# Hybrid layer of gated recurrence, windowed attention and modulated feed-forward network

A Trainium2 kernel in Tile, and a series of changes to it. Each change is traced through the code, then its result is given.

The kernel walks a flat list `items`; each item streams a weight block by DMA, ScalarE rounds it to `hi`, VectorE forms the remainder `lo`, and TensorE accumulates three products per block into PSUM. `step` issues loads, roundings and remainders a few items ahead, then the matmuls, and `run_posts` evacuates finished banks in the following steps. Generators wrapped in `Side` supply the modulation columns, the recurrence and the attention; `run_sides` advances them where a cost model sees idle time, and `fits` admits them by counting `used` against `room`. Most activations live in the 23 slots of tag `b4`, which receive their tiles at first write. Instructions are issued in code order under `tc.manual_schedule()`, with semaphores derived from the tile accesses.

## The inputs

The reference program's inputs, by name, type and shape:

~~~text
x: float32 [1, 256, 2048]
c: float32 [1, 2048]
ada_w: float32 [1, 2048, 12288]
ada_b: float32 [1, 12288]
norm1_g: float32 [1, 2048]
w_in: float32 [1, 2048, 11264]
b_in: float32 [1, 11264]
conv_w: float32 [1, 4, 2048]
conv_b: float32 [1, 2048]
lru_wa: float32 [1, 16, 128, 128]
lru_ba: float32 [1, 2048]
lru_wx: float32 [1, 16, 128, 128]
lru_bx: float32 [1, 2048]
lru_lambda: float32 [1, 2048]
sinks: float32 [1, 16]
w_lru_out: float32 [1, 2048, 2048]
w_attn_out: float32 [1, 2048, 2048]
w_o: float32 [1, 2048, 2048]
norm2_g: float32 [1, 2048]
w_ffn_in: float32 [1, 2048, 11264]
w_ffn_out: float32 [1, 5632, 2048]
final_g: float32 [2048]
~~~

## The kernel

This version passes the check below.

~~~python
import math
from contextlib import ExitStack
import concourse.bass as bass
import concourse.tile as tile
from concourse import mybir
from concourse.masks import make_identity
from concourse._compat import with_exitstack
F32 = mybir.dt.float32
F32R = mybir.dt.float32r
AF = mybir.ActivationFunctionType
ALU = mybir.AluOpType
AX = mybir.AxisListType
PSUM = bass.MemoryType.PSUM
P = 128
D = 2048
S = 256
NK = D // P
HID = 5632
NH = HID // P
EPS = 1e-6
NEG = -1.0e30
QK = 128 ** -0.5
CH = 1024
V_C, V_N1, V_N2 = 0, 16, 32
V_BIN = 48
V_CW = V_BIN + 88
V_CB = V_CW + 64
V_BA, V_BX, V_LAM = V_CB + 16, V_CB + 32, V_CB + 48
V_ADA = V_CB + 64
V_SINK = V_ADA + 96
NV = V_SINK + 16
SL_U, SL_LG, SL_Q, SL_K, SL_V, SL_GL, SL_GA = 0, 4, 8, 12, 13, 14, 18
ADA_T = (0, 1, 2, 3, 4)
PIECES = ((0, 3), (3, 7), (7, 11), (11, 16))
AHEAD, N_HI, N_LO, N_ADA, N_B4 = 6, 4, 3, 2, 23
SLACK = 1.5
T_PE, T_DVE, T_ACT, T_DMA = 2.62 / 1024, 1.13 / 1024, 0.95 / 1024, 1.46 / 1024
@with_exitstack
def hybrid_layer(
    ctx: ExitStack, tc, vecs, x_t, c_row, ada_t, ada_g, w_in, bv_row, lru_w, w_lru, w_att, w_o,
    w_f1, w_f2a, w_f2b, w_f2c, fg_row, out,
):
    nc = tc.nc
    ctx.enter_context(tc.manual_schedule())
    const = ctx.enter_context(tc.tile_pool(name="const", bufs=1))
    wp = ctx.enter_context(tc.tile_pool(name="wp", bufs=1))
    hp = ctx.enter_context(tc.tile_pool(name="hp", bufs=2))
    bp = ctx.enter_context(tc.tile_pool(name="bp", bufs=N_B4))
    ap_ = ctx.enter_context(tc.tile_pool(name="ap", bufs=1))
    sp = ctx.enter_context(tc.tile_pool(name="sp", bufs=2))
    ps_w = ctx.enter_context(tc.tile_pool(name="ps_w", bufs=4, space=PSUM))
    ps_m = ctx.enter_context(tc.tile_pool(name="ps_m", bufs=4, space=PSUM))
    dp = ctx.enter_context(tc.tile_pool(name="dp", bufs=1, space=bass.MemoryType.DRAM))
    used = {"b4": 0, "m": 0}
    room = {"b4": N_B4 - 1, "m": 4}
    def free(b4=0, m=0):
        used["b4"] -= b4
        used["m"] -= m
    def b4(name, dt=F32, shape=(4, S)):
        used["b4"] += 1
        return bp.tile([P, *shape], dt, tag="b4", name=name)
    def wtile(name):
        return ps_w.tile([P, 2, S], F32, tag="w", name=name)
    def mtile(name):
        used["m"] += 1
        return ps_m.tile([P, 512], F32, tag="m", name=name)
    def f32(ap):
        return ap.bitcast(F32)
    def rows(t):
        return slice(t * P, (t + 1) * P)
    c_ = [b4(f"c{i}", F32, (CH,)) for i in range(2)]
    for i in range(2):
        nc.sync.dma_start(c_[i][0:1, :], c_row[:, i * CH:(i + 1) * CH])
    vec = const.tile([P, NV], F32, name="vec")
    nc.sync.dma_start(vec, vecs)
    def load_x(name):
        ts = []
        for q in range(4):
            t = b4(f"{name}{q}")
            nc.sync.dma_start(t, x_t[:, 4 * q:4 * q + 4, :])
            ts.append(t)
        return ts
    xT = load_x("xT")
    ones = const.tile([P, P], F32, name="ones")
    nc.vector.memset(ones, 1.0)
    cact = const.tile([P, NK], F32, name="cact")
    nc.scalar.activation(cact, vec[:, V_C:V_C + NK], AF.Silu)
    crow = ap_.tile([P, D], F32, tag="pal", name="crow")
    for i in range(4):
        ps = mtile(f"c_ps{i}")
        nc.tensor.matmul(
            ps, lhsT=ones[0:1, :], rhs=c_[i // 2][0:1, (i % 2) * 512:(i % 2 + 1) * 512], start=True, stop=True
        )
        nc.scalar.activation(crow[:, i * 512:(i + 1) * 512], ps, AF.Silu)
    free(b4=2, m=4)
    ident = const.tile([P, P], F32, name="ident")
    make_identity(nc, ident)
    mask = const.tile([P, 256], F32, name="mask")
    nc.vector.memset(mask, 0.0)
    nc.gpsimd.affine_select(
        out=mask[:, 0:P], in_=mask[:, 0:P], compare_op=ALU.is_gt, fill=NEG, base=0,
        pattern=[[1, P]], channel_multiplier=-1,
    )
    nc.gpsimd.affine_select(
        out=mask[:, P:256], in_=mask[:, P:256], compare_op=ALU.is_ge, fill=NEG, base=0,
        pattern=[[-1, P]], channel_multiplier=1,
    )
    eps_t = const.tile([P, 1], F32, name="eps_t")
    nc.vector.memset(eps_t, EPS)
    clock = {"pe": 0.0, "dve": 0.0, "act": 0.0, "dma": 0.0}
    def charge(dve=0.0, act=0.0):
        clock["dve"] = max(clock["dve"], clock["pe"]) + dve
        clock["act"] = max(clock["act"], clock["pe"]) + act
    def load_time(cols):
        clock["dma"] = max(clock["dma"], clock["pe"]) + cols * T_DMA
        return clock["dma"] + 2
    posts = []
    sides = []
    def run_posts():
        for g in list(posts):
            try:
                charge(*next(g))
            except StopIteration:
                posts.remove(g)
    class Side:
        def __init__(self, gen, most=1):
            self.gen, self.most = gen, most
            self.cost = next(gen)
        def fits(self):
            c = self.cost
            return all(n == 0 or used[k] + n <= room[k] for k, n in zip(("b4", "m"), c[2:4])) and (len(c) < 5 or c[4]())
        def advance(self, force=False):
            if self.cost is None or not (force or self.fits()):
                return False
            charge(*self.cost[:2])
            self.cost = next(self.gen, None)
            return True
        def finish(self):
            while self.cost is not None:
                if not self.advance():
                    clock["pe"] += 1
    def run_sides(end):
        for s in sides:
            for _ in range(s.most):
                if s.cost is None:
                    break
                if max(clock["dve"], clock["pe"]) + s.cost[0] > end + SLACK:
                    if s.fits():
                        return
                    break
                if max(clock["act"], clock["pe"]) + s.cost[1] > end + SLACK or not s.advance():
                    break
    items = []
    live = {}
    at = {"load": 0, "hi": 0, "lo": 0}
    def do_load(i):
        src, cols = items[i][0], items[i][1]
        raw = wp.tile([P, CH], F32, tag="raw", name=f"raw{i}", bufs=AHEAD - 1)
        nc.sync.dma_start(raw[:, :cols], src)
        live[i] = [raw, None, None, load_time(cols)]
    def do_hi(i):
        cols, keep = items[i][1], items[i][4]
        if keep:
            hi = b4(f"hi{i}", F32R, (CH,))
        else:
            hi = wp.tile([P, CH], F32R, tag="hi", name=f"hi{i}", bufs=N_HI)
        nc.scalar.copy(hi[:, :cols], live[i][0][:, :cols])
        clock["act"] = max(clock["act"], live[i][3])
        charge(0, cols * T_ACT)
        live[i][1], live[i][3] = hi, clock["act"]
    def do_lo(i):
        cols, keep = items[i][1], items[i][4]
        if keep:
            lo = b4(f"lo{i}", F32R, (CH,))
        else:
            lo = wp.tile([P, CH], F32R, tag="lo", name=f"lo{i}", bufs=N_LO)
        raw, hi = live[i][0], live[i][1]
        nc.vector.tensor_tensor(lo[:, :cols], raw[:, :cols], f32(hi[:, :cols]), op=ALU.subtract)
        clock["dve"] = max(clock["dve"], live[i][3])
        charge(cols * T_DVE, 0)
        live[i][2], live[i][3] = lo, clock["dve"]
        live[i][0] = None
    def upto(what, fn, n):
        while at[what] < min(n, len(items)):
            fn(at[what])
            at[what] += 1
    def step(i):
        _, cols, mm, post, _, weight = items[i]
        run_posts()
        upto("load", do_load, i + AHEAD)
        upto("hi", do_hi, i + N_HI)
        upto("lo", do_lo, i + N_LO)
        _, hi, lo, t = live.pop(i)
        clock["pe"] = max(clock["pe"], t)
        end = clock["pe"] + cols * T_PE * weight
        mm(hi, lo)
        run_sides(end)
        clock["pe"] = end
        if post is not None:
            posts.append(post())
    def mm3(ps, l, r, start, stop):
        (lh, ll), (rh, rl) = l, r
        nc.tensor.matmul(ps, lhsT=lh, rhs=rh, start=start, stop=False, skip_group_check=True)
        nc.tensor.matmul(ps, lhsT=lh, rhs=rl, start=False, stop=False, skip_group_check=True)
        nc.tensor.matmul(ps, lhsT=ll, rhs=rh, start=False, stop=stop, skip_group_check=True)
    def add_slab(slab, name, act, k0, k1, post, in_rows=False, before=None):
        banks = []
        def products(a, b):
            def go(hi, lo):
                if a == k0:
                    if before is not None:
                        before()
                    banks.extend(wtile(f"{name}_{k0}_{i}") for i in range(2))
                for kt in range(a, b):
                    first, last = kt == k0, kt == k1 - 1
                    ah, al = act(kt)
                    c0 = (kt - a) * 512
                    if in_rows:
                        w = (hi[:, c0:c0 + 512], lo[:, c0:c0 + 512])
                        for t in range(2):
                            mm3(
                                banks[t].rearrange("p j n -> p (j n)"), (ah[:, rows(t)], al[:, rows(t)]), w, first, last
                            )
                    else:
                        for f in range(4):
                            cs = slice(c0 + f * P, c0 + (f + 1) * P)
                            mm3(
                                banks[f // 2][:, f % 2, :], (hi[:, cs], lo[:, cs]), (ah, al), first and f % 2 == 0, last
                            )
            return go
        for a in range(k0, k1, 2):
            b = min(a + 2, k1)
            items.append((
                slab[:, a * 512:b * 512], (b - a) * 512, products(a, b), (lambda: post(banks)) if b == k1 else None,
                False, 1,
            ))
    modc = const.tile([P, 6, NK], F32, name="modc")
    def ada_cols(todo, first=()):
        got = {}
        def fetch(i):
            if i < len(first):
                raws = first[i]
            elif i < len(todo):
                raw = wp.tile([P, D], F32, tag="araw", name=f"aw{todo[i][0]}_{todo[i][1]}", bufs=N_ADA)
                nc.sync.dma_start(raw, ada_t[ADA_T.index(todo[i][0]), todo[i][1]])
                raws = [raw]
            else:
                return
            got[i] = raws, load_time(D)
        yield 0, 0
        for i in range(N_ADA - 1):
            fetch(i)
        for i, (m, kt) in enumerate(todo):
            yield D * T_DVE + 0.1, 0, 0, 0, lambda: got[i][1] < clock["pe"] + 1.5
            fetch(i + N_ADA - 1)
            raws = got.pop(i)[0]
            v = V_ADA + m * NK + kt
            start, dst = vec[:, v:v + 1], modc[:, m, kt:kt + 1]
            n = D // len(raws)
            for j, r in enumerate(raws):
                nc.vector.tensor_tensor_reduce(
                    out=r, in0=r, in1=crow[:, j * n:(j + 1) * n], op0=ALU.mult, op1=ALU.add, scale=1.0,
                    scalar=start, accum_out=dst,
                )
                start = dst
            if m in (1, 4):
                g = (V_N1 if m == 1 else V_N2) + kt
                nc.vector.scalar_tensor_tensor(dst, dst, 1.0, vec[:, g:g + 1], op0=ALU.add, op1=ALU.mult)
            if m == 0:
                yield from modulated(kt)
    h_hi = hp.tile([P, NK, S], F32R, tag="h", name="h_hi")
    h_lo = hp.tile([P, NK, S], F32R, tag="h", name="h_lo")
    def hact(kt):
        while kt not in h_done:
            if not ada.advance():
                clock["pe"] += 1
        return h_hi[:, kt, :], h_lo[:, kt, :]
    normed = {}
    def x_norm(q, rx):
        nc.vector.tensor_tensor(xT[q], xT[q], rx.unsqueeze(1).broadcast_to([P, 4, S]), op=ALU.mult)
        normed[q] = True
    h_done = set()
    def modulated(kt):
        q = kt // 4
        if q not in normed:
            yield 1.13, 0
            x_norm(q, rx)
        yield 0, 0.9
        tj = sp.tile([P, S], F32, tag="t2", name=f"hx{kt}")
        nc.scalar.activation(
            tj, xT[q][:, kt % 4, :], AF.Identity, bias=modc[:, 0, kt:kt + 1], scale=modc[:, 1, kt:kt + 1],
        )
        nc.scalar.copy(h_hi[:, kt, :], tj)
        yield 0.33, 0
        nc.vector.tensor_tensor(h_lo[:, kt, :], tj, f32(h_hi[:, kt, :]), op=ALU.subtract)
        h_done.add(kt)
        if len(h_done) == NK:
            free(b4=4)
    START = [s + g for g in range(4) for s in (SL_U, SL_LG)] + [SL_K, SL_V] + list(range(SL_Q, SL_Q + 4))
    ready = set()
    acc = {}
    def start_post(i, s):
        def post(banks):
            if i == 0:
                acc[s] = b4(f"acc{s}")
            a = acc[s]
            if i > 0:
                for b in range(2):
                    a2 = a[:, 2 * b:2 * b + 2, :]
                    nc.vector.tensor_tensor(a2, banks[b], a2, op=ALU.add)
                yield 1.2, 0
            elif s == SL_V:
                for b in range(2):
                    nc.vector.tensor_tensor(
                        a[:, 2 * b:2 * b + 2, :], banks[b], bvb.rearrange("p (j n) -> p j n", n=S), op=ALU.add
                    )
                yield 1.2, 0
            else:
                for f in range(4):
                    v = V_BIN + 4 * s + f
                    nc.scalar.activation(a[:, f, :], banks[f // 2][:, f % 2, :], AF.Identity, bias=vec[:, v:v + 1])
                yield 0, 1.6
            if i == 0 and s == SL_V:
                free(b4=1)
            if i == len(PIECES) - 1:
                ready.add(s)
        return post
    def piece_ready(i):
        k0, k1 = PIECES[i]
        def before():
            if i == len(PIECES) - 1:
                sides[:0] = mix
        return before
    for i, (k0, k1) in enumerate(PIECES):
        for s in START:
            add_slab(
                w_in[s], f"wi{s}", hact, k0, k1, start_post(i, s), s == SL_V,
                piece_ready(i) if s == START[0] else None,
            )
    items[1], items[2] = items[2], items[1]
    bcs = {}
    def ada_rows():
        got = []
        def fetch(c):
            if c < NK:
                raw = wp.tile([P, D], F32, tag="araw", name=f"ag{c}", bufs=N_ADA)
                nc.sync.dma_start(raw, ada_g[c])
                got.append((raw, load_time(D)))
        yield 0, 0
        fetch(0)
        pa = ap_.tile([P, D], F32, tag="pal", name="pa")
        for kt in range(NK):
            yield D * T_DVE, 0, 0, 0, lambda: got[kt][1] < clock["pe"] + 1.5
            fetch(kt + 1)
            raw = got[kt][0]
            if kt == 0:
                nc.vector.tensor_scalar(pa, raw, cact[:, 0:1], None, op0=ALU.mult)
            else:
                nc.vector.scalar_tensor_tensor(pa, raw, cact[:, kt:kt + 1], pa, op0=ALU.mult, op1=ALU.add)
        for c in range(4):
            yield 0.6, 0
            b = V_ADA + 5 * NK + 4 * c
            dg = sp.tile([P, 4, P], F32, tag="t2", name=f"dg{c}")
            nc.vector.tensor_tensor(
                dg, ident.unsqueeze(1).broadcast_to([P, 4, P]), vec[:, b:b + 4].unsqueeze(2).broadcast_to([P, 4, P]),
                op=ALU.mult,
            )
            yield 0, 0, 0, 1
            pb = mtile(f"pb{c}")
            cs = slice(c * 512, (c + 1) * 512)
            nc.tensor.matmul(pb, lhsT=ones, rhs=pa[:, cs], start=True, stop=False)
            nc.tensor.matmul(pb, lhsT=ones, rhs=dg.rearrange("p j n -> p (j n)"), start=False, stop=True)
            yield 0, 0.55
            nc.scalar.copy(pa[:, cs], pb)
            free(m=1)
        bcs[5] = pa
    nsp = const.tile([P, NK], F32, name="nsp")
    psp = const.tile([P, NK], F32, name="psp")
    def decay(_):
        lam = vec[:, V_LAM:V_LAM + NK]
        e_ = sp.tile([P, NK], F32, tag="sm", name="e_")
        z_ = sp.tile([P, NK], F32, tag="sm2", name="z_")
        w_ = sp.tile([P, NK], F32, tag="sm3", name="w_")
        yield 0.2, 0
        nc.vector.tensor_scalar(e_, lam, -1.0, None, op0=ALU.mult)
        nc.vector.tensor_tensor(z_, e_, lam, op=ALU.max)
        yield 0, 1.5
        nc.scalar.activation(z_, z_, AF.Exp, scale=-1.0)
        yield 1, 0
        nc.vector.tensor_scalar(w_, z_, 2.0, None, op0=ALU.add)
        nc.vector.reciprocal(w_, w_)
        nc.vector.tensor_tensor(z_, z_, w_, op=ALU.mult)
        nc.vector.tensor_tensor(w_, z_, z_, op=ALU.mult)
        nc.vector.memset(nsp, 1.0 / 19.0)
        for n in (17, 15, 13, 11, 9, 7, 5, 3, 1):
            if n in (15, 9, 3):
                yield 1, 0
            nc.vector.tensor_tensor(nsp, nsp, w_, op=ALU.mult)
            nc.vector.tensor_scalar(nsp, nsp, 1.0 / n, None, op0=ALU.add)
        yield 1, 0
        nc.vector.tensor_tensor(nsp, nsp, z_, op=ALU.mult)
        nc.vector.tensor_scalar(e_, e_, 0.0, None, op0=ALU.max)
        nc.vector.scalar_tensor_tensor(psp, nsp, 2.0, e_, op0=ALU.mult, op1=ALU.add)
        nc.vector.tensor_scalar(nsp, psp, -8.0, None, op0=ALU.mult)
        nc.vector.tensor_scalar(psp, psp, 8.0, None, op0=ALU.mult)
        ready.add("decay")
    y_hi, y_lo = {}, {}
    def lru(g):
        yield 0, 0, 4, 0, lambda: {SL_U + g, SL_LG + g, "decay"} <= ready
        u, gate = acc[SL_U + g], acc[SL_LG + g]
        lw = b4(f"lw{g}", F32, (2, 4, P))
        uc, r, ig = b4(f"uc{g}"), b4(f"r{g}"), b4(f"ig{g}")
        nc.sync.dma_start(lw, lru_w[g])
        for j in range(4):
            if j % 2 == 0:
                yield 2.4, 0
            h = 4 * g + j
            cw = lambda k: vec[:, V_CW + 16 * k + h:V_CW + 16 * k + h + 1]
            nc.vector.tensor_scalar(
                uc[:, j, :], u[:, j, :], cw(3), vec[:, V_CB + h:V_CB + h + 1], op0=ALU.mult, op1=ALU.add
            )
            for k in range(3):
                d = 3 - k
                nc.vector.scalar_tensor_tensor(
                    uc[:, j, d:], u[:, j, :S - d], cw(k), uc[:, j, d:], op0=ALU.mult, op1=ALU.add
                )
        waiting = []
        def sigmoids():
            for ps, dst, i, vb in waiting:
                for j in range(2):
                    h = 4 * g + 2 * i + j
                    nc.scalar.activation(dst[:, 2 * i + j, :], ps[:, j, :], AF.Sigmoid, bias=vec[:, vb + h:vb + h + 1])
            waiting.clear()
            free(m=2)
        for i in range(2):
            yield 0, 1.4 * i, 0, 2 * (1 - i)
            if i == 1:
                sigmoids()
            for w, dst, vb in ((0, r, V_BA), (1, ig, V_BX)):
                ps = mtile(f"lr{g}{w}{i}").rearrange("p (j n) -> p j n", n=S)
                for j in range(2):
                    nc.tensor.matmul(
                        ps[:, j, :], lhsT=lw[:, w, 2 * i + j, :], rhs=uc[:, 2 * i + j, :],
                        start=j == 0, stop=True, skip_group_check=True,
                    )
                waiting.append((ps, dst, i, vb))
        free(b4=1)
        yield 0, 1.4
        sigmoids()
        a, b2 = b4(f"a{g}"), u
        yield 1.13, 2.8
        nc.vector.tensor_tensor(ig, ig, uc, op=ALU.mult)
        for j in range(4):
            h = 4 * g + j
            if j == 2:
                yield 0, 2.5
            nc.scalar.activation(a[:, j, :], r[:, j, :], AF.Exp, scale=nsp[:, h:h + 1])
            nc.scalar.activation(r[:, j, :], r[:, j, :], AF.Tanh, scale=psp[:, h:h + 1])
        nc.scalar.activation(b2, a, AF.Square)
        yield 1.13, 0
        nc.vector.scalar_tensor_tensor(b2, b2, 1.0, r, op0=ALU.add, op1=ALU.mult)
        yield 0, 2.3
        nc.scalar.activation(b2, b2, AF.Sqrt)
        yield 1.13, 2.3
        nc.vector.tensor_tensor(ig, ig, b2, op=ALU.mult)
        nc.scalar.activation(gate, gate, AF.Gelu_apprx_tanh)
        yield 2.5, 0
        for j in range(4):
            nc.vector.tensor_tensor_scan(uc[:, j, :], a[:, j, :], ig[:, j, :], 0.0, op0=ALU.mult, op1=ALU.add)
        nc.vector.tensor_tensor(uc, uc, gate, op=ALU.mult)
        free(b4=5)
        yield 0, 1
        yh, yl = b4(f"yh{g}", F32R), b4(f"yl{g}", F32R)
        nc.scalar.copy(yh, uc)
        yield 1.13, 0
        nc.vector.tensor_tensor(yl, uc, f32(yh), op=ALU.subtract)
        free(b4=1)
        y_hi[g], y_lo[g] = yh, yl
    at_hi, at_lo = {}, {}
    def attention(g):
        yield 0, 0, 3, 0, lambda: len(y_hi) == 4
        qT, kT = acc[SL_Q + g], acc[SL_K]
        vt = acc[SL_V].rearrange("p (t a) n -> p t (a n)", t=2)
        oh, ol = b4(f"oh{g}", F32R), b4(f"ol{g}", F32R)
        sink = vec[:, V_SINK + 4 * g:V_SINK + 4 * g + 4]
        for blk in range(2):
            nkeys = P * (blk + 1)
            per = 512 // nkeys
            mk = mask[:, 256 - nkeys:]
            yield 0, 0, 0, blk + 1
            pss = []
            for i in range(4 // per):
                ps = mtile(f"s{g}{blk}{i}").rearrange("p (j n) -> p j n", n=nkeys)
                for j in range(per):
                    nc.tensor.matmul(
                        ps[:, j, :], lhsT=qT[:, i * per + j, blk * P:(blk + 1) * P], rhs=kT[:, g, :nkeys],
                        start=j == 0, stop=True, skip_group_check=True,
                    )
                pss.append(ps)
            yield 0.6 * (blk + 1), 0
            if blk == 1:
                used["b4"] -= 1
            sc = b4(f"sc{g}{blk}", F32, (4, nkeys))
            free(m=blk + 1)
            for i, ps in enumerate(pss):
                nc.vector.scalar_tensor_tensor(
                    sc[:, i * per:(i + 1) * per, :], ps, QK, mk.unsqueeze(1).broadcast_to([P, per, nkeys]),
                    op0=ALU.mult, op1=ALU.add,
                )
            mx = sp.tile([P, 4], F32, tag="mx", name=f"mx{g}{blk}")
            nm = sp.tile([P, 4], F32, tag="nm", name=f"nm{g}{blk}")
            den = sp.tile([P, 4], F32, tag="den", name=f"den{g}{blk}")
            es = sp.tile([P, 4], F32, tag="es", name=f"es{g}{blk}")
            yield 0.6 * (blk + 1) + 0.3, 0
            nc.vector.tensor_reduce(mx, sc, axis=AX.X, op=ALU.max)
            nc.vector.tensor_tensor(mx, mx, sink, op=ALU.max)
            nc.vector.tensor_scalar(nm, mx, -1.0, None, op0=ALU.mult)
            nc.vector.tensor_tensor(es, sink, mx, op=ALU.subtract)
            yield 0, 2.0 + 0.5 * blk
            nc.scalar.activation(es, es, AF.Exp)
            for j in range(4):
                nc.scalar.activation(sc[:, j, :], sc[:, j, :], AF.Exp, bias=nm[:, j:j + 1], accum_out=den[:, j:j + 1])
            yield 0.8 + 0.3 * blk, 0
            nc.vector.tensor_tensor(den, den, es, op=ALU.add)
            nc.vector.reciprocal(den, den)
            for j in range(4):
                nc.vector.tensor_scalar(sc[:, j, :], sc[:, j, :], den[:, j:j + 1], None, op0=ALU.mult)
            yield 0, 0, 0, blk + 1
            pts, pTs = [], []
            for kb in range(blk + 1):
                pt = mtile(f"pt{g}{blk}{kb}")
                for j in range(4):
                    nc.tensor.transpose(pt[:, j * P:(j + 1) * P], sc[:, j, kb * P:(kb + 1) * P], ident)
                pts.append(pt)
            yield 0, 0.55 * (blk + 1)
            for kb in range(blk + 1):
                pT = sp.tile([P, 512], F32, tag="t2", name=f"pT{g}{blk}{kb}")
                nc.scalar.copy(pT, pts[kb])
                pTs.append(pT)
            free(m=blk + 1)
            yield 0, 0, 0, 1
            po = mtile(f"o{g}{blk}")
            for kb in range(blk + 1):
                nc.tensor.matmul(po, lhsT=vt[:, kb, g * P:(g + 1) * P], rhs=pTs[kb], start=kb == 0, stop=kb == blk)
            pov = po.rearrange("p (j n) -> p j n", n=P)
            dst = slice(blk * P, (blk + 1) * P)
            yield 0, 0.55
            nc.scalar.copy(oh[:, :, dst], pov)
            yield 0.6, 0
            nc.vector.tensor_tensor(ol[:, :, dst], pov, f32(oh[:, :, dst]), op=ALU.subtract)
            free(m=1)
        free(b4=2)
        at_hi[g], at_lo[g] = oh, ol
    def mixers(todo):
        for f, g in todo:
            yield from f(g)
    gl, ga, m_hi, m_lo = {}, {}, {}, {}
    def gate_post(s, i, to):
        def post(banks):
            dst = b4(f"gate{s}")
            for f in range(4):
                b = V_BIN + 4 * s + f
                nc.scalar.activation(dst[:, f, :], banks[f // 2][:, f % 2, :], AF.Sigmoid, bias=vec[:, b:b + 1])
            to[i] = dst
            yield 0, 1.8
        return post
    def lru_post(s):
        def post(banks):
            if s == 3:
                free(b4=8)
            for i in range(2):
                a2 = gl[s][:, 2 * i:2 * i + 2, :]
                nc.vector.tensor_tensor(a2, banks[i], a2, op=ALU.mult)
            yield 1.2, 0
        return post
    def att_post(s):
        def post(banks):
            for i in range(2):
                a2 = ga[s][:, 2 * i:2 * i + 2, :]
                nc.vector.tensor_tensor(a2, banks[i], a2, op=ALU.mult)
            yield 1.2, 0
            nc.vector.tensor_tensor(ga[s], ga[s], gl[s], op=ALU.add)
            yield 1.13, 0
            mh = b4(f"mh{s}", F32R)
            nc.scalar.copy(mh, ga[s])
            yield 0, 0.95
            ml = b4(f"ml{s}", F32R)
            nc.vector.tensor_tensor(ml, ga[s], f32(mh), op=ALU.subtract)
            m_hi[s], m_lo[s] = mh, ml
            free(b4=2)
            yield 1.13, 0
        return post
    def force(g):
        return any([m.advance() for m in mix])
    def of(his, los, until=None):
        def act(kt):
            g = kt // 4
            while until is not None and g not in los:
                assert until(g), (used, [x.cost for x in mix])
            while until is None and g not in los:
                run_posts()
            return his[kt // 4][:, kt % 4, :], los[kt // 4][:, kt % 4, :]
        return act
    for i in range(4):
        add_slab(w_in[SL_GL + i], f"wgl{i}", hact, 0, NK, gate_post(SL_GL + i, i, gl))
    yact = of(y_hi, y_lo, lambda g: force(g))
    aact = of(at_hi, at_lo, lambda g: force(g))
    for s in range(4):
        add_slab(w_lru[s], f"wl{s}", yact, 0, NK, lru_post(s))
    for i in range(4):
        add_slab(w_in[SL_GA + i], f"wga{i}", hact, 0, NK, gate_post(SL_GA + i, i, ga))
    for s in range(4):
        add_slab(w_att[s], f"wa{s}", aact, 0, NK, att_post(s))
    x1d = dp.tile([S, D], F32, name="x1d")
    x1T, second = [], {}
    def o_post(s):
        def post(banks):
            if s == 0:
                x1T.extend(load_x("x1T"))
                second["fs"] = b4("fs2")
            if s == 3:
                second["banks"] = banks
                return
            yield 0, 0
            for f in range(4):
                xf = x1T[s][:, f, :]
                nc.vector.scalar_tensor_tensor(
                    xf, banks[f // 2][:, f % 2, :], modc[:, 2, 4 * s + f:4 * s + f + 1], xf,
                    op0=ALU.mult, op1=ALU.add,
                )
            yield 1.3, 0
            sq = b4(f"sq{s}")
            nc.scalar.activation(sq, x1T[s], AF.Square)
            yield 0, 0.95
            nc.vector.tensor_reduce(second["fs"][:, s, :], sq.rearrange("p k s -> p s k"), axis=AX.X, op=ALU.add)
            yield 1.14, 0
        return post
    mact = of(m_hi, m_lo)
    def x_first():
        ada.finish()
    for s in range(4):
        add_slab(w_o[s], f"wo{s}", mact, 0, NK, o_post(s), before=x_first if s == 3 else None)
    def rows_of(s, t):
        pt = mtile(f"ptx{s}{t}")
        for j in range(4):
            nc.tensor.transpose(pt[:, j * P:(j + 1) * P], x1T[s][:, j, rows(t)], ident)
        return pt
    def rows_out(s, t, pt):
        xr = b4(f"xr{s}{t}", F32, (512,))
        nc.scalar.copy(xr, pt)
        nc.sync.dma_start(x1d[rows(t), s * 512:(s + 1) * 512], xr)
        free(b4=1, m=1)
    h2 = {}
    def second_norm():
        sides[:] = [ada_ffn]
        run_posts()
        while posts:
            run_posts()
        banks, fs = second["banks"], second["fs"]
        hh = h2["hi"] = hp.tile([P, NK, S], F32R, tag="h", name="h2_hi")
        hl = h2["lo"] = hp.tile([P, NK, S], F32R, tag="h", name="h2_lo")
        ps = mtile("r2_ps")[:, 0:S]
        for s in range(3):
            nc.tensor.matmul(ps, lhsT=ones, rhs=fs[:, s, :], start=s == 0, stop=False, skip_group_check=True)
        pts = [rows_of(0, 0), rows_of(0, 1)]
        sq = b4("sq3")
        for f in range(4):
            xf = x1T[3][:, f, :]
            nc.vector.scalar_tensor_tensor(
                xf, banks[f // 2][:, f % 2, :], modc[:, 2, 12 + f:13 + f], xf, op0=ALU.mult, op1=ALU.add
            )
            nc.scalar.activation(sq[:, f, :], xf, AF.Square)
        for f in range(4):
            nc.tensor.matmul(ps, lhsT=ones, rhs=sq[:, f, :], start=False, stop=f == 3, skip_group_check=True)
        r2 = b4("r2")[:, 0, :]
        nc.scalar.activation(r2, ps, AF.Sqrt, bias=eps_t, scale=1.0 / D)
        nc.vector.reciprocal(r2, r2)
        free(m=1)
        for t in range(2):
            rows_out(0, t, pts[t])
        for t in range(2):
            rows_out(1, t, rows_of(1, t))
        def scaled(p):
            for kt in (2 * p, 2 * p + 1):
                xk = x1T[kt // 4][:, kt % 4, :]
                nc.vector.scalar_tensor_tensor(xk, xk, modc[:, 4, kt:kt + 1], r2, op0=ALU.mult, op1=ALU.mult)
        def high(p):
            for kt in (2 * p, 2 * p + 1):
                nc.scalar.activation(
                    hh[:, kt, :], x1T[kt // 4][:, kt % 4, :], AF.Identity, bias=modc[:, 3, kt:kt + 1]
                )
        def low(p):
            for kt in (2 * p, 2 * p + 1):
                nc.vector.scalar_tensor_tensor(
                    hl[:, kt, :], x1T[kt // 4][:, kt % 4, :], modc[:, 3, kt:kt + 1], f32(hh[:, kt, :]),
                    op0=ALU.add, op1=ALU.subtract,
                )
        def rest():
            pts = []
            for p in range(NK // 2):
                if p < 4:
                    rows_out(2 + p // 2, p % 2, rows_of(2 + p // 2, p % 2))
                for stage, ahead in ((low, 1), (scaled, 3), (high, 2)):
                    if p + ahead < NK // 2:
                        stage(p + ahead)
                yield 1.33, 1.4
        scaled(0)
        high(0)
        low(0)
        scaled(1)
        high(1)
        scaled(2)
        charge(3.5, 1.6)
        posts.append(rest())
    h2act = lambda kt: (h2["hi"][:, kt, :], h2["lo"][:, kt, :])
    f_hi, f_lo, silu = {}, {}, {}
    def gate_f_post(s):
        def post(banks):
            sg = silu[s] = b4(f"sg{s}")
            for i in range(2):
                nc.scalar.activation(sg[:, 2 * i:2 * i + 2, :], banks[i], AF.Silu)
            yield 0, 1.1
        return post
    def up_f_post(s):
        def post(banks):
            sg = silu.pop(s)
            for i in range(2):
                a2 = sg[:, 2 * i:2 * i + 2, :]
                nc.vector.tensor_tensor(a2, banks[i], a2, op=ALU.mult)
            yield 1.2, 0
            fh = b4(f"fh{s}", F32R)
            nc.scalar.copy(fh, sg)
            yield 0, 0.95
            fl = b4(f"fl{s}", F32R)
            nc.vector.tensor_tensor(fl, sg, f32(fh), op=ALU.subtract)
            f_hi[s], f_lo[s] = fh, fl
            yield 1.13, 0
        return post
    for s in range(11):
        add_slab(w_f1[s], f"fg{s}", h2act, 0, NK, gate_f_post(s), before=second_norm if s == 0 else None)
        add_slab(w_f1[11 + s], f"fu{s}", h2act, 0, NK, up_f_post(s))
    fact = of(f_hi, f_lo)
    fin = {}
    def last_first():
        ada_ffn.finish()
        x2 = fin["x2"] = hp.tile([P, 2, D], F32, tag="h", name="x2")
        fin["fg"] = hp.tile([P, D], F32, tag="h", name="fgb")
        fin["ss"] = const.tile([P, 2, 4], F32, name="ss3")
        for n in range(3):
            for t in range(2):
                pool, tag = ((ps_w, "w"), (ps_m, "m"))[n // 2]
                fin[t, n] = pool.tile([P, 512], F32, tag=tag, name=f"pf{t}{n}")
    def fetch_last():
        yield 0, 0
        nc.sync.dma_start(fin["fg"], fg_row.partition_broadcast(P))
        for t in range(2):
            yield 0, 0
            nc.sync.dma_start(fin["x2"][:, t, :], x1d[rows(t), :])
    def out_products(jobs, t2=(0, 1), hold=None, after=None):
        def go(hi, lo):
            if hold is not None:
                hold.extend((hi, lo, j) for j in jobs)
            if jobs[0][0] == 0 and jobs[0][1] == 0:
                last_first()
                sides.append(Side(fetch_last()))
            for t in t2:
                for kt in sorted({j[0] for j in jobs}):
                    ah, al = fact(kt)
                    mine = [j for j in jobs if j[0] == kt]
                    for k, (l, w) in enumerate(((ah, hi), (ah, lo), (al, hi))):
                        for _, n, c0 in mine:
                            if (t, n) not in fin:
                                fin[t, n] = mtile(f"pl{t}")
                            nc.tensor.matmul(
                                fin[t, n], lhsT=l[:, rows(t)], rhs=w[:, c0:c0 + 512],
                                start=kt == 0 and k == 0, stop=kt == NH - 1 and k == 2,
                            )
            if after is not None:
                after()
        return go
    def residual(t, n):
        x2, ds_ = fin["x2"][:, t, n * 512:(n + 1) * 512], slice(n * 512, (n + 1) * 512)
        y = sp.tile([P, 512], F32, tag="t2", name=f"y{t}{n}")
        nc.vector.tensor_tensor(y, fin[t, n], bcs[5][:, ds_], op=ALU.mult)
        nc.vector.tensor_tensor(x2, y, x2, op=ALU.add)
        yield
        nc.scalar.activation(y, x2, AF.Square, accum_out=fin["ss"][:, t, n:n + 1])
    def first_blocks():
        for n in range(3):
            for t in range(2):
                g = residual(t, n)
                next(g)
                yield 1.2, 0
                next(g, None)
                yield 0, 0.7
        for t in range(2):
            x2 = fin["x2"][:, t, :3 * 512]
            nc.vector.tensor_tensor(x2, x2, fin["fg"][:, :3 * 512], op=ALU.mult)
            yield 1.7, 0
    for kt in range(0, NH, 2):
        for i in range(2):
            items.append((w_f2a[kt + i], CH, out_products([(kt + i, 0, 0), (kt + i, 1, 512)]), None, False, 1))
        items.append((
            w_f2b[kt // 2], CH, out_products([(kt, 2, 0), (kt + 1, 2, 512)]),
            first_blocks if kt == NH - 2 else None, False, 1,
        ))
    N_HOLD = 4
    held = []
    def finish(t):
        for _ in residual(t, 3):
            pass
        st = sp.tile([P, 1], F32, tag="st", name=f"st3{t}")
        nc.vector.tensor_reduce(st, fin["ss"][:, t, :], axis=AX.X, op=ALU.add)
        r = sp.tile([P, 1], F32, tag="r3", name=f"r3{t}")
        nc.scalar.activation(r, st, AF.Sqrt, bias=eps_t, scale=1.0 / D)
        nc.vector.reciprocal(r, r)
        x2, fg, o = fin["x2"][:, t, :], fin["fg"], out[rows(t), :]
        nc.scalar.activation(x2[:, :1024], x2[:, :1024], AF.Copy, scale=r)
        nc.sync.dma_start(o[:, :1024], x2[:, :1024])
        nc.vector.scalar_tensor_tensor(x2[:, 1536:], x2[:, 1536:], r, fg[:, 1536:], op0=ALU.mult, op1=ALU.mult)
        nc.vector.tensor_scalar(x2[:, 1024:1536], x2[:, 1024:1536], r, None, op0=ALU.mult)
        nc.sync.dma_start(o[:, 1024:], x2[:, 1024:])
    def last_rows():
        for hi, lo, j in held:
            out_products([j], (1,))(hi, lo)
    for kt in range(0, NH, 2):
        late = kt >= NH - 2 * N_HOLD
        items.append((
            w_f2c[kt // 2], CH,
            out_products(
                [(kt, 3, 0), (kt + 1, 3, 512)], (0,) if late else (0, 1), held if late else None,
                last_rows if kt == NH - 2 else None,
            ),
            None, late, 0.5 if late else 1,
        ))
    todo = iter([(decay, 0)] + [(f, g) for f in (lru, attention) for g in range(4)])
    mix = [Side(mixers(todo)) for _ in range(2)]
    ada_ffn = Side(ada_rows())
    cols = [(m, kt) for kt in range(NK) for m in (1, 0)] + [(m, kt) for m in (2, 4, 3) for kt in range(NK)]
    first = []
    for i in range(4):
        parts = []
        for j in range(2):
            n = 2 * i + j
            r = wp.tile([P, CH], F32, tag="raw", name=f"af{n}", bufs=AHEAD - 1) if n < 5 else b4(f"af{n}", F32, (CH,))
            nc.sync.dma_start(r, ada_t[ADA_T.index(cols[i][0]), cols[i][1], :, j * CH:(j + 1) * CH])
            parts.append(r)
        first.append(parts)
    upto("load", do_load, AHEAD - 1)
    ada = Side(ada_cols(cols, first), 2)
    sides.append(ada)
    sqx = []
    for q in range(4):
        sq = b4(f"sqx{q}")
        nc.scalar.activation(sq, xT[q], AF.Square)
        sqx.append(sq)
    rx_ps = mtile("rx_ps")[:, 0:S]
    for kt in range(NK):
        nc.tensor.matmul(rx_ps, lhsT=ones, rhs=sqx[kt // 4][:, kt % 4, :], start=kt == 0, stop=kt == NK - 1)
    rx = const.tile([P, S], F32, name="rx")
    nc.scalar.activation(rx, rx_ps, AF.Sqrt, bias=eps_t, scale=1.0 / D)
    free(b4=7, m=1)
    ada.advance(True)
    ada.advance(True)
    nc.vector.reciprocal(rx, rx)
    x_norm(0, rx)
    while 0 not in h_done:
        ada.advance(True)
    upto("hi", do_hi, N_HI - 1)
    while 1 not in h_done:
        ada.advance(True)
    bvb = b4("bvb", F32, (512,))
    nc.sync.dma_start(bvb, bv_row.partition_broadcast(P))
    clock.update(pe=0.0, dve=0.0, act=0.0, dma=0.0)
    for i in range(len(items)):
        step(i)
    finish(0)
    finish(1)
def _layout(i):
    import numpy as np
    f = lambda n: np.asarray(i[n])
    col = lambda v: v.reshape(-1, P).T
    def slabs(w):
        n = w.shape[1] // 512
        return w.reshape(NK, P, n, 512).transpose(2, 1, 0, 3).reshape(n, P, NK * 512)
    def pairs(w):
        return w.reshape(NH // 2, 2, P, 512).transpose(0, 2, 1, 3).reshape(NH // 2, P, CH)
    ada_w, ada_b = f("ada_w")[0], f("ada_b")[0]
    vecs = np.concatenate(
        [col(f("c")[0]), col(f("norm1_g")[0]), col(f("norm2_g")[0]), col(f("b_in")[0])]
        + [col(f("conv_w")[0, k]) for k in range(4)]
        + [col(f("conv_b")[0]), col(f("lru_ba")[0]), col(f("lru_bx")[0]), col(f("lru_lambda")[0]), col(ada_b)]
        + [np.broadcast_to(f("sinks")[0], (P, 16))],
        axis=1,
    )
    a_t = np.stack([ada_w[:, m * D:(m + 1) * D].T.reshape(NK, P, D) for m in ADA_T])
    lru = np.stack([f("lru_wa")[0], f("lru_wx")[0]]).reshape(2, 4, 4, P, P).transpose(1, 3, 0, 2, 4)
    w2 = f("w_ffn_out")[0]
    made = {
        "vecs": vecs, "x_t": f("x")[0].T.reshape(NK, P, S).transpose(1, 0, 2), "c_row": f("c"), "ada_t": a_t, "ada_g": ada_w[:, 5 * D:].reshape(NK, P, D),
        "w_in": slabs(f("w_in")[0]), "bv_row": f("b_in")[0, 6656:7168], "lru_w": lru,
        "w_lru": slabs(f("w_lru_out")[0]), "w_att": slabs(f("w_attn_out")[0]), "w_o": slabs(f("w_o")[0]),
        "w_f1": slabs(f("w_ffn_in")[0]), "w_f2a": w2[:, :CH].reshape(NH, P, CH),
        "w_f2b": pairs(w2[:, CH:CH + 512]), "w_f2c": pairs(w2[:, CH + 512:]),
        "fg_row": f("final_g"),
    }
    return {k: np.ascontiguousarray(v) for k, v in made.items()}
def kernel(**inputs):
    import concourse.bacc as _bacc
    from concourse.bass_utils import run_bass_kernel_spmd as _run
    nc = _bacc.Bacc("TRN2", target_bir_lowering=False, num_devices=1)
    arrays, args = {}, []
    for name, a in _layout(inputs).items():
        arrays[f"in_{name}_dram"] = a
        args.append(
            nc.dram_tensor(f"in_{name}_dram", a.shape, mybir.dt.from_np(a.dtype), kind="ExternalInput").ap()
        )
    args.append(nc.dram_tensor("out_dram", (S, D), F32, kind="ExternalOutput").ap())
    with tile.TileContext(nc) as tc:
        hybrid_layer(tc, *args)
    r = _run(nc, [arrays], core_ids=[0])
    return r.results[0]["out_dram"].reshape(1, S, D)
~~~

## The check

Each version is built for the chip and then run in the instruction-level simulator with its race detector on. The run must end, and the outputs must be finite and agree with the reference within bounds. A version can fail by a data race (a PSUM bank conflict among them), a semaphore race, a deadlock, NaN or inf, wrong values, a read of memory that it has not written, or a refusal by the build. The simulator fills memory that was never written with NaN and refuses most reads of bytes that still belong to an earlier tile. Tile gives a tile its slot at its first write; tiles of one tag take their slots in the order in which the code first writes them, while other ready work may be reordered; a deadlock over slots is found when the kernel is built.

## Change 1, to the kernel above

~~~diff
--- before.py
+++ after.py
@@ -330,6 +330,10 @@
         def before():
             if i == len(PIECES) - 1:
                 sides[:0] = mix
+            for kt in range(k0, k1 if i else 2):
+                while kt not in h_done:
+                    if not ada.advance():
+                        clock["pe"] += 1
         return before
     for i, (k0, k1) in enumerate(PIECES):
         for s in START:
~~~

The hook returned by `piece_ready` now advances `ada` until `h_done` holds the piece's k-tiles, or the first two for the first piece, before the banks are taken. Two things are to be checked: whether `ada.advance()` can always progress inside this loop without `run_posts`, and whether the DVE and ACT work it issues early waits on nothing issued only after it.

The entries of `ada_cols` yield `D * T_DVE + 0.1, 0, 0, 0` and a lambda: no `b4`, no `m`, only `got[i][1] < clock["pe"] + 1.5`. `got[i][1]` is a fixed number and each refusal runs `clock["pe"] += 1`, so the lambda turns true. `modulated` yields pairs, which `fits` never refuses. The first 32 entries of `cols` cover kt 0 to 15, and the hook asks for 3–6, 7–10 and 11–15; 0 and 1 are done in the preamble. No post sets any of these conditions, so the loop ends.

The early work reads or writes `raw`, `crow`, `vec`, `modc`, `xT`, `rx`, `tj`, `h_hi` and `h_lo`; none of it touches PSUM. `fetch(i + N_ADA - 1)` reuses the `araw` slot of entry i-1, whose reduction is already issued. On `nc.sync`, raw i+5 takes the slot of raw i, whose `do_lo` was issued in step i-2. `run_posts` opened the same step, so the previous slab's bank reads also stand ahead. Every wait points backwards.

Verdict: it passes the check.

Result: the version passed the check.

## Change 2, on top of change 1

~~~diff
--- before.py
+++ after.py
@@ -270,11 +270,7 @@
                 yield from modulated(kt)
     h_hi = hp.tile([P, NK, S], F32R, tag="h", name="h_hi")
     h_lo = hp.tile([P, NK, S], F32R, tag="h", name="h_lo")
-    def hact(kt):
-        while kt not in h_done:
-            if not ada.advance():
-                clock["pe"] += 1
-        return h_hi[:, kt, :], h_lo[:, kt, :]
+    hact = lambda kt: (h_hi[:, kt, :], h_lo[:, kt, :])
     normed = {}
     def x_norm(q, rx):
         nc.vector.tensor_tensor(xT[q], xT[q], rx.unsqueeze(1).broadcast_to([P, 4, S]), op=ALU.mult)
@@ -840,6 +836,7 @@
     todo = iter([(decay, 0)] + [(f, g) for f in (lru, attention) for g in range(4)])
     mix = [Side(mixers(todo)) for _ in range(2)]
     ada_ffn = Side(ada_rows())
+    bvb = b4("bvb", F32, (512,))
     cols = [(m, kt) for kt in range(NK) for m in (1, 0)] + [(m, kt) for m in (2, 4, 3) for kt in range(NK)]
     first = []
     for i in range(4):
@@ -851,6 +848,7 @@
             parts.append(r)
         first.append(parts)
     upto("load", do_load, AHEAD - 1)
+    nc.sync.dma_start(bvb, bv_row.partition_broadcast(P))
     ada = Side(ada_cols(cols, first), 2)
     sides.append(ada)
     sqx = []
@@ -873,8 +871,6 @@
     upto("hi", do_hi, N_HI - 1)
     while 1 not in h_done:
         ada.advance(True)
-    bvb = b4("bvb", F32, (512,))
-    nc.sync.dma_start(bvb, bv_row.partition_broadcast(P))
     clock.update(pe=0.0, dve=0.0, act=0.0, dma=0.0)
     for i in range(len(items)):
         step(i)
~~~

The change makes `hact` a plain lookup without its wait loop, and creates and loads `bvb` before the `sqx` tiles are written. Two things are to be checked: whether the `b4` slots suffice with `bvb` written before `sqx0` to `sqx3`, and whether `h_hi` and `h_lo` at each `kt`, including 2, are written in program order before the matmuls that read them.

Besides `c0` and `c1`, the `b4` tiles written up to `sqx3` are four `xT`, `af5` to `af7`, `bvb` and four `sqx`: 14 of 23 in all, so the count suffices. First writes within a tag follow code order, however, so `sqx0` waits for the DMA into `bvb`, which stands on `nc.sync` behind five `do_load` calls. `af0` to `af4` fill the five `raw` slots. Entry (1, 0) releases `af0` and `af1` to raw 0 and 1; raw 2 needs the slot of `af2`. Its reader, entry (0, 0), is issued behind `nc.vector.reciprocal(rx, rx)`, and VectorE is strict FIFO (the Trainium skill, "PSUM — Partial Sum Buffer"). `rx` needs `rx_ps`, `rx_ps` needs `sqx0`, `sqx0` needs `bvb`, and `bvb` stands behind raw 2. The circle is closed.

The lookup holds a second fault. After the swap `items[2]` calls `hact(2)`, while the hook waited only for 0 and 1. `ada` is gated on `got[4][1]` = 5.84 + 5 × 2.92 + 2 = 22.44 with `clock["pe"]` below 9, so `h_hi[:, 2, :]` is read unwritten. The deadlock is found first, at build.

Verdict: it deadlocks.

Result: the version deadlocked.

~~~text
DeadlockException: Deadlock detected!
Tile raw2_159 (needed by I-160, InstDMACopy from kernel.py::159) is waiting for a slot of tag 'raw' of pool 'wp' (bufs=5); all of that tag's slots are held by af2_143, af3_145, af4_147, raw0_155, raw1_157.
If the tiles on a line above must be live at the same time, raise bufs= for their tag or give some of them another tag.
  line 919, in kernel: with tile.TileContext(nc) as tc:
~~~

## Change 3, to the kernel above

~~~diff
--- before.py
+++ after.py
@@ -52,7 +52,7 @@
     ps_m = ctx.enter_context(tc.tile_pool(name="ps_m", bufs=4, space=PSUM))
     dp = ctx.enter_context(tc.tile_pool(name="dp", bufs=1, space=bass.MemoryType.DRAM))
     used = {"b4": 0, "m": 0}
-    room = {"b4": N_B4 - 1, "m": 4}
+    room = {"b4": N_B4 - 2, "m": 4}
     def free(b4=0, m=0):
         used["b4"] -= b4
         used["m"] -= m
~~~

The change lowers `room["b4"]` from `N_B4 - 1` to `N_B4 - 2`, leaving the pool itself at 23 slots. Two things are to be checked: whether `lru` and `attention` can still meet their `b4` requests whenever `yact` or `aact` forces them, with the `gate` tiles counted, and whether a mixer already admitted can reach its `free` calls while the other is held back.

When the `START` slabs are done `used["b4"]` is 14, the `acc` tiles, plus what a running mixer holds; an `lru` ends with no net change. `lru` asks for 4. With up to three `gl` gates an idle pair fits, 14 + 3 + 4 = 21, and `SL_LG + 3` is ready before the first gate slab begins. With four gates a running `lru` stands at 22; its `free(b4=5)` leaves 17, and the mixer waiting at its entry fits, 17 + 4 = 21. Both `run_sides` and `force` try that mixer before the runner's next advance; `yh` and `yl` then make 23, the pool's slots. `aact` comes after `free(b4=8)` in `lru_post`: 14 + 4 - 8 + 4 = 14. Each `attention` leaves one more, so the fourth asks 14 + 3 + 3 = 20. The requests are met.

Past its entry, no yield of `lru` or `attention` asks for `b4`. They ask for at most two `m` tiles out of four, and a mixer held at its entry owns none. The admitted one therefore reaches every `free`, and `force` returns true.

Verdict: it passes the check.

Result: the version passed the check.
